# A change to a kernel

A Trainium2 kernel in Tile. Each change is traced through the code before it is run; then its result is given, and at the end why.

## The inputs

From the reference program:

~~~python
D_MODEL = 1024
BATCH = 1
SEQ = 256
DEPTH = 1
PLE_DIM = 256
N_DIFF_HEADS = 8
DIFF_HEAD_DIM = 64
DIFF_V_DIM = 2 * DIFF_HEAD_DIM
N_RET_HEADS = 4
RET_KEY_DIM = 128
RET_VAL_DIM = 2 * RET_KEY_DIM
D_FF = 4 * D_MODEL
Q_BLOCK = 128
RET_CHUNK = 128
EPS = 1e-6
DIFF_QK_W = N_DIFF_HEADS * 2 * DIFF_HEAD_DIM
DIFF_V_W = N_DIFF_HEADS * DIFF_V_DIM
RET_QK_W = N_RET_HEADS * RET_KEY_DIM
RET_V_W = N_RET_HEADS * RET_VAL_DIM
IN_SPLITS = (DIFF_QK_W, DIFF_QK_W, DIFF_V_W,
             RET_QK_W, RET_QK_W, RET_V_W, RET_V_W,
             D_MODEL, D_MODEL)
D_IN = sum(IN_SPLITS)
D_MIX = D_MODEL
MLA_HEADS = 8
MLA_NOPE = 64
MLA_ROPE = 32
MLA_V = 64
MLA_Q_RANK = 384
MLA_KV_RANK = 256
ROPE_BASE = 10000.0
MOBA_HEADS = 8
MOBA_HEAD_DIM = 64
MOBA_BLOCK = 256
MOBA_TOPK = 3
D_FF_2 = 2816
FFN_RES = 0.5
NEG_INF = -1e30
IN_SPLITS_2 = (MLA_Q_RANK, MLA_KV_RANK, MLA_ROPE,
             MOBA_HEADS * MOBA_HEAD_DIM, MOBA_HEADS * MOBA_HEAD_DIM, MOBA_HEADS * MOBA_HEAD_DIM)
def setup_inputs(seed=0):
    out = dict(first_inputs(seed))
    for name, value in second_inputs(seed + 1).items():
        if name != "x":
            out[name + "_2"] = value
    return out
def setup_inputs(seed=0):
    import zlib
    import numpy as np
    out = dict(_drawn_inputs(seed))
    spreads = {}
    factors = {'g_mix': 2.747,
     'lam_k1': 4.012,
     'lam_q2': 4.191,
     'g_diff_sub': 6.138,
     'g_ret_sub': 8.0,
     'g_mlp': 3.106,
     'g_ple': 200.0,
     'ffn1_norm_2': 6.52,
     'mix_norm_2': 6.453,
     'mla_q_norm_2': 8.0,
     'mla_kv_norm_2': 8.0,
     'ffn2_norm_2': 7.572,
     'final_norm_2': 20.45}
    for name, (base, spread) in spreads.items():
        noise = np.random.default_rng([zlib.crc32(name.encode()), seed]).standard_normal(out[name].shape)
        drawn = base * np.exp(spread * noise) if base else spread * noise
        out[name] = __import__('jax').numpy.asarray(drawn.astype(out[name].dtype))
    for name, factor in factors.items():
        out[name] = (out[name] * factor).astype(out[name].dtype)
    return out
~~~

## The kernel

This version passes the check below. Parts that the changes do not touch are left out, as marked.

~~~python
import math
from collections import deque
from contextlib import ExitStack
import numpy as np
import concourse.bacc as bacc
import concourse.bass as bass
import concourse.tile as tile
from concourse import mybir
from concourse.bass_utils import run_bass_kernel_spmd
F32 = mybir.dt.float32
F32R = mybir.dt.float32r
I32 = mybir.dt.int32
AF = mybir.ActivationFunctionType
OP = mybir.AluOpType
AX = mybir.AxisListType
S = 256
D = 1024
EPS = 1e-6
BIG = 1e32
LAM_INIT = 0.8 - 0.6 * math.exp(0.0)
SLOPES = [2.0 ** -(h + 1) for h in range(8)]
MLA_SCALE = 96.0 ** -0.5
RET_SCALE = 128.0 ** -0.5
N_RAW = 3
N_HL = 5
N_R = 12
L_PLE = 2
L_MIX = 3
L_FFN = 3
Y1 = 2
Y2 = 2
Y3 = 1
N_WARM = 6
N_L = 4
N_P = 2
N_F = 10
class Pair:
    def __init__(self, hi, lo):
        self.hi, self.lo = hi, lo
class Banks:
    def __init__(self, ps, name):
        self.tiles = [ps.tile([128, 512], F32, name=f"{name}_{b}") for b in range(2)]
    def __getitem__(self, key):
        return self.tiles[key[1]][(key[0],) + key[2:]]
class Net:
    def __init__(self, nc, tc, ctx, I, out):
        self.nc, self.tc, self.I, self.out = nc, tc, I, out
        self.sb = ctx.enter_context(tc.tile_pool(name="sb", bufs=1))
        self.tmp = ctx.enter_context(tc.tile_pool(name="tmp", bufs=2))
        self.ps = ctx.enter_context(tc.tile_pool(name="ps", bufs=1, space=bass.MemoryType.PSUM))
        ctx.enter_context(tc.manual_schedule())
        self.raw = [self.sb.tile([128, 2048], F32, name=f"raw{i}") for i in range(N_RAW)]
        self.wh = [self.sb.tile([128, 1024], F32R, name=f"wh{i}") for i in range(N_HL)]
        self.wl = [self.sb.tile([128, 1024], F32R, name=f"wl{i}") for i in range(N_HL)]
        self.rfree = deque(self.sb.tile([128, 1024], F32R, name=f"r{i}") for i in range(N_R))
        self.ffree = deque(self.sb.tile([128, 1024], F32, name=f"f{i}") for i in range(N_F))
        self.G = [Banks(self.ps, f"g{i}") for i in range(2)]
        self.B01 = Banks(self.ps, "b01")
        self.B2 = self.ps.tile([128, 512], F32, name="b2")
        self.B3 = self.ps.tile([128, 512], F32, name="b3")
        self.ng = 0
        self.nsmall = 0
        self.pieces = []
        self.units = []
        self.queue = deque()
        self.active = []
        self.wait = 0
        self.held = set()
        self.Lfree = deque(self.sb.tile([128, 2, 384], F32, name=f"L{i}") for i in range(N_L))
        self.pfree = deque(self.sb.tile([128, 2, 384], F32, name=f"pT{i}") for i in range(N_P))
    def R(self):
        self.minr = min(getattr(self, "minr", 99), len(self.rfree) - 1)
        return self.rfree.popleft()
    def Fs(self):
        self.minf = min(getattr(self, "minf", 99), len(self.ffree) - 1)
        return self.ffree.popleft()
    def freeR(self, *ts):
        self.rfree.extend(ts)
    def freeF(self, *ts):
        self.ffree.extend(ts)
    def small(self, n, dt=F32):
        self.nsmall += 1
        return self.sb.tile([128, n], dt, name=f"sm{self.nsmall}")
    def few(self, n, dt=F32):
        return self.tmp.tile([128, 8], dt, name="few", tag="few", bufs=96)[:, :n]
    def pair(self, n):
        hs = [self.R() for _ in range((n + 3) // 4)]
        ls = [self.R() for _ in range((n + 3) // 4)]
        p = Pair([hs[t // 4][:, t % 4 * 256:t % 4 * 256 + 256] for t in range(n)],
                 [ls[t // 4][:, t % 4 * 256:t % 4 * 256 + 256] for t in range(n)])
        p.slots = hs + ls
        p.hs, p.ls = hs, ls
        return p
    def mm(self, out, a, b, start, stop):
        self.nc.tensor.matmul(out, a, b, start=start, stop=stop, skip_group_check=True)
    def mm3(self, out, ah, al, bh, bl, start, stop):
        self.mm(out, ah, bh, start, False)
        self.mm(out, ah, bl, False, False)
        self.mm(out, al, bh, False, stop)
    def tr(self, out, a, n=128):
        self.nc.tensor.transpose(out, a, self.ident[:n, :n])
    def act(self, out, a, f=AF.Copy, **k):
        self.nc.scalar.activation(out, a, f, **k)
    def tt(self, out, a, b, op):
        self.nc.vector.tensor_tensor(out, a, b, op=op)
    def ts(self, out, a, s1, s2, op0, op1=None):
        if op1 is None:
            self.nc.vector.tensor_scalar(out, a, s1, None, op0=op0)
        else:
            self.nc.vector.tensor_scalar(out, a, s1, s2, op0=op0, op1=op1)
    def stt(self, out, a, s, b, op0, op1):
        self.nc.vector.scalar_tensor_tensor(out, a, s, b, op0=op0, op1=op1)
    def sub_hi(self, lo, z, hi):
        self.tt(lo, z, hi.bitcast(F32), OP.subtract)
# ... lines 115 to 138 left out
    def piece(self, parts, units):
        p = len(self.pieces)
        self.pieces.append(parts)
        for i, (off, size, u) in enumerate(units):
            u["piece"], u["off"], u["size"] = p, off, size
            u["last"] = i == len(units) - 1
            self.units.append(u)
    def dma_piece(self, p, part=None):
        if p >= len(self.pieces):
            return
        raw = self.raw[p % N_RAW]
        for src, off, a, pitch, c0, n in self.pieces[p]:
            dst = raw[:, off:off + a * pitch].rearrange("p (a b) -> p a b", b=pitch)[:, :, c0:c0 + n]
            k = slice(0, a) if part is None else slice(part * (a // 2), (part + 1) * (a // 2))
            self.nc.sync.dma_start(dst[:, k, :], src[:, k, :])
    def wsrc(self, j):
        u = self.units[j]
        n = u["size"]
        return (self.raw[u["piece"] % N_RAW][:, u["off"]:u["off"] + n],
                self.wh[j % N_HL][:, :n], self.wl[j % N_HL][:, :n])
    def split_hi(self, upto):
        while self.nhi <= min(upto, len(self.units) - 1):
            src, hi, _ = self.wsrc(self.nhi)
            self.act(hi, src)
            self.nhi += 1
    def split_lo(self, upto):
        while self.nlo <= min(upto, len(self.units) - 1):
            src, hi, lo = self.wsrc(self.nlo)
            self.sub_hi(lo, src, hi)
            u = self.units[self.nlo]
            if u["last"]:
                self.dma_piece(u["piece"] + N_RAW)
            self.nlo += 1
    @staticmethod
    def wap(w, r0, nk, c0, n):
        return w[r0:r0 + 128 * nk, c0:c0 + n].rearrange("(k p) n -> p k n", p=128)
    def unit(self, pe, pre=None, post=None):
        return {"pe": pe, "pre": pre, "post": post}
    def run_units(self):
        held = deque()
        for i, u in enumerate(self.units):
            self.at = i
# ... lines 181 to 189 left out
            if u["post"]:
                held.append(u["post"])
            while held and (self.xstat or not getattr(held[0], "scaled", False)):
                held.popleft()()
    def launch(self, gen, gap=1, when=None):
        self.queue.append((gen, gap, when, self.at + 2))
    def step(self):
        for g in list(self.active):
            try:
                next(g)
            except StopIteration:
                self.active.remove(g)
        self.wait -= 1
        while self.queue and self.wait <= 0:
# ... lines 204 to 208 left out
            next(gen)
            self.active.append(gen)
    def now(self, gen):
        self.active.append(gen)
    def want(self, *banks):
        while self.held & set(banks):
            yield
    def get(self, free):
        while not free:
            yield
        return free.popleft()
    def drain(self, cond):
        n = 0
        while not cond():
            self.at += 1
            self.step()
            n += 1
            assert n < 200, "tasks do not end"
        self.drained = getattr(self, "drained", 0) + n
    def ws_pe(self, outs, act, kts, first, last, n=512):
        def pe(hi, lo):
            js, ts = range(len(kts)), range(n // 128)
            for j, t in ([(j, t) for t in ts for j in js] if last else [(j, t) for j in js for t in ts]):
                c = slice(j * n + t * 128, j * n + t * 128 + 128)
                a, kt = act(), kts[j]
                self.mm3(outs()[t], hi[:, c], lo[:, c], a.hi[kt], a.lo[kt],
                         first and j == 0 and t % 2 == 0, last and j == len(kts) - 1)
        return pe
    def as_pe(self, outs, act, kts, n, first, last, blocks=(0, 1)):
        def pe(hi, lo):
            a = act()
            for j, kt in enumerate(kts):
                for b in blocks:
                    t = slice(b * 128, b * 128 + 128)
                    c = slice(j * n, j * n + n)
                    o = outs()[b]
                    self.mm(o, a.hi[kt][:, t], hi[:, c], first and j == 0, False)
                    self.mm(o, a.hi[kt][:, t], lo[:, c], False, False)
                    self.mm(o, a.lo[kt][:, t], hi[:, c], False, last and j == len(kts) - 1)
        return pe
    def gemm(self, w, act, c0, kind, post, kts=range(8), r0=0, pre=None, n=512, scaled=False, per=None, halves=False):
        kts = list(kts)
        st = {}
        def begin():
            if pre:
                pre()
            st["g"] = self.G[self.ng % 2]
            self.ng += 1
        def outs():
            g = st["g"]
            if kind == "ws":
                return [g[:, t // 2, t % 2 * 256:t % 2 * 256 + 256] for t in range(4)]
            return [g[:, b, :n] for b in range(2)]
        def end():
            post(st["g"])
        end.scaled = scaled
        if halves:
            for h in range(2):
                def outs2(h=h):
                    return [st["g"][:, h, t * 256:t * 256 + 256] for t in range(2)]
                def end2(h=h):
                    post(st["g"], h)
                end2.scaled = scaled
                us = []
                for i in range(2):
                    f = self.ws_pe(outs2, act, kts[4 * i:4 * i + 4], i == 0, i == 1, 256)
                    us.append((1024 * i, 1024, self.unit(f, begin if h == i == 0 else None, end2 if i else None)))
                self.piece([(self.wap(w, r0 + 128 * kts[0], 8, c0 + 256 * h, 256), 0, 8, 256, 0, 256)], us)
            return
        per = per or (2 if n > 256 else 4)
        units = []
        for i in range(0, len(kts), per):
            ks = kts[i:i + per]
            first, last = i == 0, i + per >= len(kts)
            f = (self.ws_pe(outs, act, ks, first, last) if kind == "ws"
                 else self.as_pe(outs, act, ks, n, first, last))
            units.append((ks, self.unit(f, begin if first else None, end if last else None)))
        for i in range(0, len(units), 2):
            two = units[i:i + 2]
            ks = [k for u in two for k in u[0]]
            us, off = [], 0
            for kk, u in two:
                us.append((off, len(kk) * n, u))
                off += len(kk) * n
            self.piece([(self.wap(w, r0 + 128 * ks[0], len(ks), c0, n), 0, len(ks), n, 0, n)], us)
    def prologue(self):
        nc, sb, I = self.nc, self.sb, self.I
        x = I["x"]
        xt = [self.Fs(), self.Fs()]
        def load_x(h):
            for b in range(2):
                c = slice(h * 512, h * 512 + 512)
                nc.sync.dma_start(xt[b][:, c], x[0, b * 128:b * 128 + 128, c])
# ... lines 302 to 305 left out
        rows0 = sb.tile([8, 128], F32, name="rows0")
        rows = sb.tile([62, 128], F32, name="rows")
        def load_gain(name, n, dst):
            nc.sync.dma_start(dst, bass.AP(tensor=I[name].tensor, offset=I[name].offset, ap=[[128, n], [1, 128]]))
# ... lines 310 to 325 left out
        self.ones = sb.tile([128, 128], F32, name="ones")
        nc.gpsimd.memset(self.ones, 1.0)
        self.ident = sb.tile([128, 128], F32, name="ident")
# ... lines 329 to 331 left out
        self.g = sb.tile([128, 70], F32, name="gains")
        self.rb = sb.tile([128, 256], F32, name="rb")
        self.rb1 = sb.tile([128, 256], F32, name="rb1")
        self.diag = sb.tile([128, 2, 128], F32, name="diag")
        self.acc = [sb.tile([128, 256], F32, name=f"acc{i}") for i in range(2)]
# ... lines 337 to 340 left out
        gm = self.gc("g_mix")
        banks = [self.B01[:, 0], self.B01[:, 1], self.B2, self.B3] + [self.G[1][:, i % 2, i // 2 * 256:] for i in range(4)]
        def warm(n):
            for _ in range(n):
                self.mm(self.G[0][:, 0, 0:128], self.ones, self.ones, True, True)
        def transposes(ts):
            for t in ts:
                for b in range(2):
                    self.tr(banks[t][:, b * 128:b * 128 + 128], xt[b][:, t * 128:t * 128 + 128])
        warm(4)
        transposes(range(2))
        nc.tensor.transpose(self.B3[:, 504:512], rows0, self.ident[:8, :8])
        self.act(self.g[:, 0:8], self.B3[:, 504:512])
        transposes(range(2, 4))
        transposes(range(4, 8))
        warm(N_WARM)
        self.nhi = self.nlo = 0
        for t in range(8):
# ... lines 359 to 393 left out
    def gc(self, name):
        r0 = self.gcol[name][0]
        return lambda t: self.g[:, r0 + t:r0 + t + 1]
    def rest_of_prologue(self):
        nc, sb, I = self.nc, self.sb, self.I
        s1, s2 = self.Fs(), self.Fs()
        self.dm = sb.tile([128, 384], F32, name="dm")
# ... lines 401 to 409 left out
        self.pt = sb.tile([128, 2, 256], F32, name="p_tok")
# ... lines 411 to 436 left out
        self.decay = sb.tile([128, 4, 384], F32, name="decay")
# ... lines 438 to 441 left out
    def positions(self):
        nc, sb = self.nc, self.sb
# ... lines 444 to 446 left out
        P = self.I["positions_2"]
# ... lines 448 to 451 left out
        yield
        nc.vector.tensor_copy(pq, posc)
        nc.vector.tensor_copy(pk, posr)
        self.dm2, self.mask = self.decay[:, 0, :], self.decay[:, 1, :]
        for c, k, b in ((slice(0, 128), slice(0, 128), 0), (slice(128, 384), slice(0, 256), 1)):
# ... lines 457 to 477 left out
        self.CC = sb.tile([128, 2, 32], F32, name="rope_cos")
        self.SS = sb.tile([128, 2, 32], F32, name="rope_sin")
# ... lines 480 to 487 left out
    def causal(self, t, fill):
        for c in (slice(0, 128), slice(256, 384)):
            self.nc.gpsimd.affine_select(t[:, c], t[:, c], pattern=[[-1, 128]], compare_op=OP.is_ge, fill=fill,
                                         base=0, channel_multiplier=1)
    def make_diag(self, r=None):
        r = self.r if r is None else r
        for b in range(2):
            self.ts(self.diag[:, b, :], self.ident, r[:, b:b + 1], None, OP.mult)
    def bcast(self, rb):
        self.mm(self.B3[:, 256:512], self.ones, self.diag.rearrange("p a b -> p (a b)"), True, True)
        self.act(rb, self.B3[:, 256:512])
    def mean_sq(self, a, o):
        for b in range(2):
            self.mm(o[:, b:b + 1], a[:, b * 128:b * 128 + 128], self.mean_col, True, True)
# ... lines 502 to 520 left out
    def add_up(self, a, cs):
        for i, c in enumerate(cs[1:]):
            self.nc.gpsimd.tensor_tensor(a, a if i else cs[0], c, op=OP.add)
    def chain(self, ts, weighted=False, late=2):
# ... lines 525 to 527 left out
        for _ in range(late):
            yield
        yield from self.want("B3")
        o, ms = self.B3[:, 0:4], self.few(4)
        for i in range(2 if weighted else 1):
            self.mean_sq(self.acc[i], o[:, 2 * i:2 * i + 2])
# ... lines 534 to 541 left out
        yield
        yield from self.want("B3")
        self.bcast(self.rb)
        self.xstat = True
        if weighted:
            self.make_diag(self.r1)
            yield
            yield
            yield from self.want("B3")
            self.bcast(self.rb1)
            gf = self.gc("g_final")
# ... lines 553 to 558 left out
    def xtile(self, t):
        return self.xT[t // 4][:, t % 4 * 256:t % 4 * 256 + 256]
# ... lines 561 to 574 left out
    def group_tiles(c, h=None):
        return range(4 * c, 4 * c + 4) if h is None else range(4 * c + 2 * h, 4 * c + 2 * h + 2)
    def drop_x(self):
        if self.xn.slots:
            self.freeR(*self.xn.slots)
            self.xn.slots = []
    def lo_x(self, t, g):
        self.stt(self.nx.lo[t], self.xtile(t), g(t), self.nx.hi[t].bitcast(F32), OP.mult, OP.subtract)
    def rb2(self, rb=None):
        rb = self.rb if rb is None else rb
        return rb[:, None, :].to_broadcast([128, 2, 256])
    @staticmethod
    def v2(ap):
        return ap.rearrange("p (a b) -> p a b", b=256)
    def split2(self, zs, hi, lo):
        for _ in self.split2_later(zs, hi, lo):
            pass
    def split2_later(self, zs, hi, lo):
        cs = [slice(0, 512), slice(512, 1024)]
        for z, c in zip(zs, cs):
            self.act(hi[:, c], z)
        yield
        for z, c in zip(zs, cs):
            self.sub_hi(lo[:, c], z, hi[:, c])
    def ev_rows(self, g, scale=None):
        f = self.Fs()
        for b in range(2):
            z = self.v2(f[:, b * 512:b * 512 + 512])
            if scale is None:
                self.tt(z, self.v2(g[:, b]), self.rb2(), OP.mult)
            else:
                self.stt(z, self.v2(g[:, b]), scale, self.rb2(), OP.mult, OP.mult)
        return f
    def ev_tok(self, g, f=AF.Copy):
        s = self.Fs()
        for b in range(2):
            self.act(s[:, b * 512:b * 512 + 512], g[:, b], f, scale=self.r[:, b:b + 1])
        return s
    def block1_mix(self):
        w = self.I["w_in"][0]
        X = lambda: self.xn
        self.qa, self.ka, self.va = {}, {}, {}
        def qk(dst, key, c0, scale=None):
            def post(g):
                dst[key] = self.ev_rows(g, scale)
            self.gemm(w, X, c0, "ws", post, scaled=True)
        def vv(dst, key, c0, after=None):
            def post(g):
                dst[key] = self.ev_tok(g)
                if after:
                    after()
            self.gemm(w, X, c0, "as", post, scaled=True)
# ... lines 627 to 637 left out
        def heads(i):
            def go():
                self.dY[i] = self.Fs()
                if i == 0:
                    self.ya, self.yr = self.pair(8), self.pair(8)
                for l in range(4):
                    self.launch(self.diff_head(i, l), 3)
                self.launch(self.diff_norm(i), 1, lambda: self.dn[i] == 4)
            return go
# ... lines 647 to 652 left out
        def rets():
            for c in range(2):
                self.rY[c] = self.Fs()
            for h in range(4):
                self.launch(self.ret_head(h), 2)
            self.launch(self.ret_norm(), 1, lambda: self.rn == 4 and len(self.rg) == 2)
        vv(self.ret, "v1", 4608, rets)
        def gr(c):
            def post(g):
                self.rg[c] = self.ev_tok(g, AF.Silu)
            self.gemm(w, X, 5120 + 512 * c, "as", post)
# ... lines 664 to 668 left out
        def gate(key, c0, drop=False):
            def sigmoid(f):
                self.act(f, f, AF.Sigmoid)
                yield
            def post(g):
                self.gate[key] = self.ev_rows(g)
                self.now(sigmoid(self.gate[key]))
                if drop:
                    self.drop_x()
            self.gemm(w, X, c0, "ws", post)
# ... lines 679 to 683 left out
        def post_r(c):
            def post(g):
                f = self.gate["r", c]
                for b in range(2):
                    s = slice(b * 512, b * 512 + 512)
                    self.tt(f[:, s], f[:, s], g[:, b], OP.mult)
            return post
        def post_a(c):
            def post(g):
                f, a = self.gate["r", c], self.gate["a", c]
                hi, lo = self.mix.hs[c], self.mix.ls[c]
                for b in range(2):
                    s = slice(b * 512, b * 512 + 512)
                    self.tt(a[:, s], a[:, s], g[:, b], OP.mult)
                    self.tt(a[:, s], a[:, s], f[:, s], OP.add)
                self.split2([a[:, 0:512], a[:, 512:1024]], hi, lo)
                self.freeF(f, a)
                if c == 1:
                    self.freeR(*self.ya.slots, *self.yr.slots)
            return post
        def need(cond):
            return lambda: self.drain(cond)
        for c in range(2):
            self.gemm(self.I["w_branch_ret"][0], yr, 512 * c, "ws", post_r(c), pre=need(lambda: self.rfin))
        def need_a():
            self.drain(lambda: self.dfin[0] and self.dfin[1])
            if not hasattr(self, "mix"):
                self.mix = self.pair(8)
        for c in range(2):
            self.gemm(self.I["w_branch_diff"][0], ya, 512 * c, "ws", post_a(c), pre=need_a)
        def post_o(c):
            def post(g, h=None):
                def add(t):
                    i = t % 4
                    self.tt(self.xtile(t), self.xtile(t), g[:, i // 2, i % 2 * 256:i % 2 * 256 + 256], OP.add)
                ts = self.group_tiles(c, h)
                self.new_x(ts, add, self.gc("g_mlp"))
                if ts[-1] == 7:
                    self.freeR(*self.mix.slots)
                self.now(self.chain(ts))
            return post
        for c in range(2):
            self.gemm(self.I["w_out"][0], lambda: self.mix, 512 * c, "ws", post_o(c), halves=c == 1)
    def scores(self, q, k):
        for e in range(2):
            self.mm(self.B01[:, e, 0:128], q[e][:, 0:128], k[e][:, 0:128], True, True)
        for e in range(2):
            self.mm(self.B01[:, e, 128:384], q[e][:, 128:256], k[e], True, True)
    def softmax(self, logits, L):
        logits(L)
        nm, s, rs = self.few(4), self.few(4), self.few(4)
        for b, c in ((0, slice(0, 128)), (1, slice(128, 384))):
            self.nc.vector.tensor_reduce(nm[:, 2 * b:2 * b + 2], L[:, :, c], axis=AX.X, op=OP.max, negate=True)
        yield
        for b, c in ((0, slice(0, 128)), (1, slice(128, 384))):
            for e in range(2):
                i = 2 * b + e
                self.act(L[:, e, c], L[:, e, c], AF.Exp, bias=nm[:, i:i + 1], accum_out=s[:, i:i + 1])
        yield
        self.nc.vector.reciprocal(rs, s)
        return rs
    def probsT(self, ps, src, dst):
        for i in range(3):
            self.tr(ps[:, i * 128:i * 128 + 128], src[:, i * 128:i * 128 + 128])
        self.act(dst, ps[:, 0:384])
    def values(self, o, n, pT, v):
        for qb, ks in ((0, (0,)), (1, (0, 1))):
            for kb in ks:
                t = slice(qb * 128, qb * 128 + 128) if kb == 0 else slice(256, 384)
                self.mm(o[:, qb * n:qb * n + n], pT[:, t], v(kb), kb == 0, kb == qb)
    def diff_head(self, i, l):
# ... lines 755 to 757 left out
        L = yield from self.get(self.Lfree)
        yield from self.want("B01")
        self.scores([self.qa[i][r, c] for r in rows], [self.ka[i][r, c] for r in rows])
        def logits(L):
            for e in range(2):
                self.stt(L[:, e], self.dm, -SLOPES[h], self.B01[:, e, 0:384], OP.mult, OP.add)
        rs = yield from self.softmax(logits, L)
        rl = self.few(2)
        self.ts(rl, rs[:, 1::2], self.lam[:, 0:1], None, OP.mult)
        for b, cc in ((0, slice(0, 128)), (1, slice(128, 384))):
            self.ts(L[:, 1, cc], L[:, 1, cc], rl[:, b:b + 1], None, OP.mult)
            self.stt(L[:, 0, cc], L[:, 0, cc], rs[:, 2 * b:2 * b + 1], L[:, 1, cc], OP.mult, OP.subtract)
        yield
        yield
        pT = yield from self.get(self.pfree)
        yield from self.want("B2")
        self.probsT(self.B2, L[:, 0], pT[:, 0])
        self.Lfree.append(L)
        yield
        yield from self.want("B3")
        o = self.B3[:, 0:256]
        self.values(o, 128, pT[:, 0], lambda kb: self.va[i][:, kb * 512 + l * 128:kb * 512 + l * 128 + 128])
        self.pfree.append(pT)
        Y = self.dY[i][:, c]
        self.act(Y, o)
        junk = self.tmp.tile([128, 256], F32, name="jk", tag="jk", bufs=2)
        for b in range(2):
            bs = slice(b * 128, b * 128 + 128)
            self.act(junk[:, bs], Y[:, bs], AF.Square, accum_out=self.dss[i][:, 2 * l + b:2 * l + b + 1])
        self.dn[i] += 1
    def split_rows(self, o, g, hi, lo):
        for a, gc, h in zip(o, g, hi):
            self.act(h, a, scale=gc)
        yield
        for a, gc, h, l in zip(o, g, hi, lo):
            self.stt(l, a, gc, h.bitcast(F32), OP.mult, OP.subtract)
    def diff_norm(self, i):
        self.freeF(self.qa[i], self.ka[i], self.va[i])
        ms = self.few(8)
        self.ts(ms, self.dss[i], 1.0 / 128, EPS, OP.mult, OP.add)
        r = self.rsqrt(ms, 8, self.dss[i])
        yield
        Y = self.dY[i]
        for l in range(4):
            for b in range(2):
                s = Y[:, l * 256 + b * 128:l * 256 + b * 128 + 128]
                self.ts(s, s, r[:, 2 * l + b:2 * l + b + 1], None, OP.mult)
        yield
        yield
        for p in range(2):
            yield from self.want("B2")
            self.held.add("B2")
            for l in (2 * p, 2 * p + 1):
                for b in range(2):
                    self.tr(self.B2[:, l % 2 * 256 + b * 128:l % 2 * 256 + b * 128 + 128],
                            Y[:, l * 256 + b * 128:l * 256 + b * 128 + 128])
            t = 4 * i + 2 * p
            yield from self.split_rows([self.B2[:, 0:256], self.B2[:, 256:512]], [self.gd[:, 0:1]] * 2,
                                       self.ya.hi[t:t + 2], self.ya.lo[t:t + 2])
            self.held.remove("B2")
            yield
        self.freeF(Y)
        self.dfin[i] = True
    def ret_head(self, h):
        c = slice(h * 256, h * 256 + 256)
        q, k = self.ret["q"][:, c], self.ret["k"][:, c]
        p = self.B2
        pT = yield from self.get(self.pfree)
        yield from self.want("B2")
        self.mm(p[:, 0:256], k[:, 0:128], q, True, True)
        self.mm(p[:, 256:384], k[:, 128:256], q[:, 128:256], True, True)
        self.stt(pT[:, 0], p[:, 0:384], RET_SCALE, self.decay[:, h, :], OP.mult, OP.mult)
        yield
        yield
        yield from self.want("B3")
        o = self.B3
        v = self.ret[f"v{h // 2}"]
        self.values(o, 256, pT[:, 0], lambda kb: v[:, kb * 512 + h % 2 * 256:kb * 512 + h % 2 * 256 + 256])
        self.pfree.append(pT)
        Y = self.rY[h // 2][:, h % 2 * 512:h % 2 * 512 + 512]
        self.act(Y, o)
        junk = self.tmp.tile([128, 256], F32, name="jk", tag="jk", bufs=2)
        for b in range(2):
            self.act(junk, Y[:, b * 256:b * 256 + 256], AF.Square, accum_out=self.rss[:, 2 * h + b:2 * h + b + 1])
        self.rn += 1
    def ret_norm(self):
        self.freeF(*self.ret.values())
        ms = self.few(8)
        self.ts(ms, self.rss, 1.0 / 256, EPS, OP.mult, OP.add)
        r = self.rsqrt(ms, 8, self.rss)
        yield
        def scale(h):
            for b in range(2):
                s = self.rY[h // 2][:, h % 2 * 512 + b * 256:h % 2 * 512 + b * 256 + 256]
                g = self.rg[h // 2][:, b * 512 + h % 2 * 256:b * 512 + h % 2 * 256 + 256]
                self.stt(s, s, r[:, 2 * h + b:2 * h + b + 1], g, OP.mult, OP.mult)
        scale(0)
        yield
        gr = self.gc("g_ret_sub")
        for h in range(4):
            if h < 3:
                scale(h + 1)
            yield from self.want("B3")
            self.held.add("B3")
            Y = self.rY[h // 2][:, h % 2 * 512:h % 2 * 512 + 512]
            o = [self.B3[:, j * 256:j * 256 + 256] for j in range(2)]
            for j in range(2):
                for b in range(2):
                    self.tr(o[j][:, b * 128:b * 128 + 128], Y[:, b * 256 + j * 128:b * 256 + j * 128 + 128])
            yield from self.split_rows(o, [gr(2 * h), gr(2 * h + 1)], self.yr.hi[2 * h:2 * h + 2],
                                       self.yr.lo[2 * h:2 * h + 2])
            self.held.remove("B3")
            yield
        self.freeF(*self.rY.values(), *self.rg.values())
        self.rfin = True
    def down_tiles(self):
        return [self.B01[:, t // 2, t % 2 * 256:t % 2 * 256 + 256] for t in range(4)] + \
               [(self.B2, self.B3)[t // 2][:, t % 2 * 256:t % 2 * 256 + 256] for t in range(4)]
    def down(self, w, i, r0, act, nk, first, last, post):
        for c in range(2):
            us = []
            if last and c == 1 and nk == 4:
                for h in range(2):
                    f = self.ws_pe(lambda h=h: self.down_tiles()[4 + 2 * h:6 + 2 * h], act, range(4), first, last, 256)
                    us.append((h * 1024, 1024, self.unit(f, None, lambda h=h: post(1, h))))
                self.piece([(self.wap(w, r0, nk, 512 + 256 * h, 256), 1024 * h, nk, 256, 0, 256) for h in range(2)], us)
                continue
            for j in range(0, nk, 2):
                f = self.ws_pe(lambda c=c: self.down_tiles()[4 * c:4 * c + 4], act, [j, j + 1],
                               first and j == 0, last and j + 2 == nk)
                p = (lambda c=c: post(c)) if j + 2 == nk else None
                us.append((j * 512, 1024, self.unit(f, None, p)))
            self.piece([(self.wap(w, r0, nk, 512 * c, 512), 0, nk, 512, 0, 512)], us)
    def split_free(self, f, hh):
        yield from self.split2_later([f[:, 0:512], f[:, 512:1024]], hh.hs[0], hh.ls[0])
        self.freeF(f)
# ... lines 894 to 896 left out
        def up(i):
            def post(g):
                hh = self.h[i] = self.pair(4)
                f = self.ev_rows(g)
                zs = [f[:, 0:512], f[:, 512:1024]]
                for z in zs:
                    self.stt(z, z, 0.0, z, OP.max, OP.mult)
                self.now(self.split_free(f, hh))
            self.gemm(w1, lambda: self.xn, 512 * i, "ws", post, scaled=True)
        def dn(i):
            def post(c, h=None):
                if c == 1 and h != 0:
                    self.freeR(*self.h[i].slots)
                if i == 7:
                    tiles = self.down_tiles()
                    ts = self.group_tiles(c, h)
                    self.new_x(ts, lambda t: self.tt(self.xtile(t), self.xtile(t), tiles[t], OP.add), self.gc("g_ple"))
                    self.now(self.chain(ts))
            self.down(w2, i, 512 * i, lambda: self.h[i], 4, i == 0, i == 7, post)
# ... lines 916 to 923 left out
    def also(f, g):
        def both():
            if f:
                f()
            g()
        return both
    def side_of_ffn(self):
        self.now(self.p_split())
        self.now(self.positions())
    def p_split(self):
        slot = self.R()
        self.pp = Pair([slot[:, 0:256], slot[:, 256:512]], [slot[:, 512:768], slot[:, 768:1024]])
        self.pp_slot = slot
        g = self.G[self.ng % 2]
        self.ng += 1
        for j in range(2):
            for b in range(2):
                self.tr(g[:, 0, j * 256 + b * 128:j * 256 + b * 128 + 128], self.pt[:, b, j * 128:j * 128 + 128])
        self.act(slot[:, 0:512], g[:, 0])
        yield
        self.sub_hi(slot[:, 512:1024], g[:, 0], slot[:, 0:512])
    def ple(self):
        self.pw = {}
        def post_p(c):
            def post(g):
                f = self.pw[c] = self.Fs()
                for b in range(2):
                    self.act(f[:, b * 512:b * 512 + 512], g[:, b])
                if c == 1:
                    self.freeR(self.pp_slot)
            return post
# ... lines 955 to 966 left out
                def add(t):
                    if t % 2 == 0:
                        b = t % 4 // 2
                        self.tt(sg[b], sg[b], f[:, b * 512:b * 512 + 512], OP.mult)
                        x = self.xT[c][:, b * 512:b * 512 + 512]
                        self.tt(x, x, sg[b], OP.add)
# ... lines 973 to 981 left out
    def swiglu(self, pre, g_next, final=False):
# ... lines 983 to 985 left out
        def silu(f, n=1024):
            self.act(f[:, 0:n], f[:, 0:n], AF.Silu)
            yield
            for c in range(0, n, 512):
                self.tt(self.v2(f[:, c:c + 512]), self.v2(f[:, c:c + 512]), self.rb2(), OP.mult)
        def gate(i):
            def post(g):
                f = sg[i] = self.ev_rows(g)
                self.now(silu(f))
            self.gemm(wg, lambda: self.xn, 512 * i, "ws", post, scaled=True)
        def up(i):
            def post(g):
                hh = self.h[i] = self.pair(4)
                f = sg[i]
                for b in range(2):
                    s = slice(b * 512, b * 512 + 512)
                    self.tt(f[:, s], f[:, s], g[:, b], OP.mult)
                self.now(self.split_free(f, hh))
            self.gemm(wu, lambda: self.xn, 512 * i, "ws", post)
        def both():
            st = {}
            def begin():
                st["g"] = self.G[self.ng % 2]
                self.ng += 1
            def outs():
                return [st["g"][:, t // 2, t % 2 * 256:t % 2 * 256 + 256] for t in range(4)]
            def post():
                self.now(later(st["g"]))
            def later(g):
                hh = self.h[5] = self.pair(2)
                f = self.Fs()
                self.tt(self.v2(f[:, 0:512]), self.v2(g[:, 0]), self.rb2(), OP.mult)
                yield
                yield from silu(f, 512)
                self.tt(f[:, 0:512], f[:, 0:512], g[:, 1], OP.mult)
                yield
                self.act(hh.hs[0][:, 0:512], f[:, 0:512])
                yield
                self.sub_hi(hh.ls[0][:, 0:512], f[:, 0:512], hh.hs[0][:, 0:512])
                self.freeF(f)
            for i in range(2):
                us = []
                for j in range(2):
                    k = 4 * i + 2 * j
                    f = self.ws_pe(outs, lambda: self.xn, [k, k + 1], k == 0, k == 6)
                    us.append((j * 1024, 1024, self.unit(f, begin if k == 0 else None, post if k == 6 else None)))
                self.piece([(self.wap(wg, 512 * i, 4, 2560, 256), 0, 4, 512, 0, 256),
                            (self.wap(wu, 512 * i, 4, 2560, 256), 0, 4, 512, 256, 256)], us)
# ... lines 1034 to 1037 left out
            def post(c):
                if c == 1:
                    self.freeR(*self.h[i].slots)
                if i == 5:
                    assert self.x1_done
                    tiles = self.down_tiles()
                    for ts in [range(4)] if c == 0 else [range(4, 6), range(6, 8)]:
                        self.new_x(ts, lambda t: self.stt(self.xtile(t), tiles[t], 0.5, self.xtile(t), OP.mult, OP.add),
                                   self.gc(g_next))
                        self.now(self.chain(ts, late=L_MIX))
# ... lines 1048 to 1057 left out
    def down_final(self, wd, i, nk):
        def outs(c):
            return lambda: [self.B01[:, c, :], (self.B2, self.B3)[c]]
        if i < 5:
            for c in range(2):
                us = []
                for j in range(0, nk, 2):
# ... lines 1065 to 1068 left out
                    p = (lambda: self.freeR(*self.h[i].slots)) if i < 4 and c == 1 and j + 2 == nk else None
                    us.append((j * 512, 1024, self.unit(f, None, p)))
                self.piece([(self.wap(wd, 512 * i, nk, 512 * c, 512), 0, nk, 512, 0, 512)], us)
            return
        self.put_off = [[], []]
        def fin():
            self.fss = self.small(4)
            for c in range(2):
                self.finish(0, c)
            for c in range(2):
                for f, hi, lo in self.put_off[c]:
                    f(hi, lo)
                self.finish(1, c)
# ... lines 1082 to 1084 left out
    def first_block(self, outs, i, kts, c):
        def pe(hi, lo):
            self.as_pe(outs, lambda: self.h[i], kts, 512, False, i == 5, (0,))(hi, lo)
            self.put_off[c].append((self.as_pe(outs, lambda: self.h[i], kts, 512, False, i == 5, (1,)), hi, lo))
        return pe
    def finish(self, b, c):
        f, ss = self.xtok[b], self.fss[:, 2 * b + c:2 * b + c + 1]
        cs = [slice(0, 512), slice(512, 1024)]
        s = cs[c]
        o = self.B01[:, c, :] if b == 0 else (self.B2, self.B3)[c]
        self.stt(f[:, s], o, 0.5, f[:, s], OP.mult, OP.add)
        self.act(self.xsq[:, s], f[:, s], AF.Square, accum_out=ss)
# ... lines 1097 to 1108 left out
        def put_out():
            self.stt(f[:, s], f[:, s], r, self.grow[:, s], OP.mult, OP.mult)
            self.nc.sync.dma_start(self.out[0, rows, s], f[:, s])
# ... lines 1112 to 1114 left out
    def x_tokens(self):
# ... lines 1116 to 1124 left out
        for c in range(2):
            for b in range(2):
                p = (self.B01[:, 0], self.B01[:, 1], self.B2, self.B01[:, 0])[n]
                n += 1
                yield from self.want("B01", "B2")
                for i in range(4):
                    self.tr(p[:, i * 128:i * 128 + 128], self.xtile(4 * c + i)[:, b * 128:b * 128 + 128])
# ... lines 1132 to 1134 left out
    def block2_mix(self):
        w = self.I["w_in_2"][0]
        X = lambda: self.xn
# ... lines 1138 to 1142 left out
        def post_c(c):
            def post(g):
                for b in range(2):
                    if c == 0:
                        self.cF[b] = self.Fs()
                    self.act(self.cF[b][:, c * 336:c * 336 + 336], g[:, b, 0:336])
                if c == 1:
                    self.now(self.latents())
            return post
# ... lines 1152 to 1154 left out
        def uq(i):
            def post(g):
                f = self.mla["qF", i] = self.Fs()
                for b in range(2):
                    self.act(f[:, b * 384:b * 384 + 384], g[:, b, 0:384], scale=self.rq[:, b:b + 1])
                self.now(self.rope(f))
            self.gemm(wq, lambda: self.cq, 384 * i, "as", post, kts=range(3), n=384,
                      pre=lambda: self.drain(lambda: self.latent))
        def ukv(i):
            def post(g):
# ... lines 1165 to 1167 left out
                for b in range(2):
# ... lines 1169 to 1173 left out
                    self.act(v, kv[:, :, 64:128], scale=self.rkv[:, b:b + 1])
                    self.nc.vector.tensor_copy(fk[:, :, 64:96], self.kr[:, b, None, :].to_broadcast([128, 4, 32]))
                if i == 1:
                    self.freeR(*self.cT)
# ... lines 1178 to 1180 left out
        def moba():
            for j in range(4):
                self.launch(self.attn_pair(j, "moba"))
        def post_m(key, scale):
            def post(g):
                self.m[key] = self.ev_rows(g, scale)
                if key == "k":
                    moba()
            return post
        def post_mv(g):
            self.drop_x()
            self.m["v"] = self.ev_tok(g)
# ... lines 1193 to 1203 left out
            def begin():
                if k == 0:
                    for c in range(2):
                        st[c] = self.G[self.ng % 2]
                        self.ng += 1
                self.drain(lambda: (("mla", "moba")[k // 4], k % 4) in self.adone)
            def pe(hi, lo):
                o = self.oT[k // 4]
                for t in range(8):
                    c, p = slice(t * 128, t * 128 + 128), st[t // 4][:, t % 4 // 2, t % 2 * 256:t % 2 * 256 + 256]
                    self.mm3(p, hi[:, c], lo[:, c], o.hi[k % 4], o.lo[k % 4], k == 0 and t % 2 == 0, k == 7)
            def post():
                for c in range(2):
                    self.post_o2(c, st[c])
# ... lines 1218 to 1221 left out
    def post_o2(self, c, g):
        def add(t):
            i = t % 4
            self.tt(self.xtile(t), self.xtile(t), g[:, i // 2, i % 2 * 256:i % 2 * 256 + 256], OP.add)
        for ts in [range(4)] if c == 0 else [range(4, 6), range(6, 8)]:
            self.new_x(ts, add, self.gc("ffn2_norm_2"))
            self.now(self.chain(ts, late=L_FFN))
        if c == 1:
            self.freeR(*self.oT[0].slots, *self.oT[1].slots)
            self.now(self.x_tokens())
    def latents(self):
        ss, ms = self.few(4), self.few(4)
        junk = self.Fs()
        for b in range(2):
            self.act(junk[:, 0:384], self.cF[b][:, 0:384], AF.Square, scale=self.r[:, b:b + 1], accum_out=ss[:, b:b + 1])
            self.act(junk[:, 384:640], self.cF[b][:, 384:640], AF.Square, scale=self.r[:, b:b + 1],
                     accum_out=ss[:, 2 + b:3 + b])
        yield
# ... lines 1240 to 1244 left out
        def tiles(ts, o, bank):
            yield from self.want(bank)
            self.held.add(bank)
            for t, p in zip(ts, o):
                for b in range(2):
                    self.tr(p[:, b * 128:b * 128 + 128], self.cF[b][:, t * 128:t * 128 + 128])
            yield from self.split_rows(o, [gs[t] for t in ts], [his[t] for t in ts], [los[t] for t in ts])
            self.held.remove(bank)
        yield from tiles((0, 1), [self.B2[:, 0:256], self.B2[:, 256:512]], "B2")
        self.ts(ms[:, 0:2], ss[:, 0:2], 1.0 / 384, EPS, OP.mult, OP.add)
        self.ts(ms[:, 2:4], ss[:, 2:4], 1.0 / 256, EPS, OP.mult, OP.add)
# ... lines 1256 to 1259 left out
        self.cq, self.ckv = Pair(his[:3], los[:3]), Pair(his[3:], los[3:])
        yield from tiles((2, 3), [self.B3[:, 0:256], self.B3[:, 256:512]], "B3")
        yield from tiles((4,), [self.B01[:, 0, 0:256]], "B01")
        self.latent = True
        yield
        kr = self.kr = self.sb.tile([128, 2, 32], F32, name="kr")
        t1, t2 = (junk[:, i:i + 64].rearrange("p (b c) -> p b c", c=32) for i in (0, 64))
        for b in range(2):
            self.ts(t1[:, b], self.cF[b][:, 640:672], self.r[:, b:b + 1], None, OP.mult)
# ... lines 1269 to 1271 left out
        self.tt(kr, t1, t2, OP.add)
        self.freeF(junk, *self.cF.values())
    def rope(self, f):
        t = self.tmp.tile([128, 4, 32], F32, name="rt", tag="rt")
        for b in range(2):
            v = f[:, b * 384:b * 384 + 384].rearrange("p (h c) -> p h c", c=96)
            x, x1, x2 = v[:, :, 64:96], v[:, :, 64:80], v[:, :, 80:96]
            C = self.CC[:, b, None, :].to_broadcast([128, 4, 32])
# ... lines 1280 to 1286 left out
    def attn_pair(self, j, kind):
        if kind == "mla":
            qf, kf = self.mla["qF", j // 2], self.mla["kF", j // 2]
            T = self.Fs()
            yield from self.want("B2", "B3")
            for e in range(2):
                p = (self.B2, self.B3)[e]
                for i, f in enumerate((qf, kf)):
                    for b in range(2):
# ... lines 1296 to 1303 left out
            def logits(L):
                for e in range(2):
                    self.stt(L[:, e], self.B01[:, e, 0:384], MLA_SCALE, self.mask, OP.mult, OP.add)
        else:
            c = slice(j * 256, j * 256 + 256)
# ... lines 1309 to 1311 left out
            def logits(L):
                for e in range(2):
                    self.stt(L[:, e], self.dm2, -SLOPES[2 * j + e], self.B01[:, e, 0:384], OP.mult, OP.add)
        L = yield from self.get(self.Lfree)
        yield from self.want("B01")
        self.scores(q, k)
        if kind == "mla":
            self.freeF(T)
        rs = yield from self.softmax(logits, L)
        for _ in range(Y1):
            yield
        pT = yield from self.get(self.pfree)
        while v is None:
            v = self.m.get("v")
            if v is None:
                yield
        yield from self.want("B2", "B3")
        for e in range(2):
            self.probsT((self.B2, self.B3)[e], L[:, e], pT[:, e])
        self.Lfree.append(L)
        for _ in range(Y2):
            yield
        if key not in self.oT:
            self.oT[key] = self.pair(4)
        o = self.oT[key]
        yield from self.want("B2")
        p = self.B2[:, 0:256].rearrange("p (b e d) -> p b e d", e=2, d=64)
        for b, ks in ((0, (0,)), (1, (0, 1))):
            for e in range(2):
                for kb in ks:
                    t = slice(b * 128, b * 128 + 128) if kb == 0 else slice(256, 384)
                    self.mm(p[:, b, e], pT[:, e, t], v[:, kb * 512 + j * 128 + e * 64:kb * 512 + j * 128 + e * 64 + 64],
                            b == e == kb == 0, kb == b)
        self.pfree.append(pT)
        y = self.tmp.tile([128, 256], F32, name="jk", tag="jk", bufs=2)
        self.tt(y.rearrange("p (n d) -> p n d", d=64), self.B2[:, 0:256].rearrange("p (n d) -> p n d", d=64),
                rs[:, :, None].to_broadcast([128, 4, 64]), OP.mult)
        for _ in range(Y3):
            yield
        yield from self.want("B3")
        self.held.add("B3")
        z = self.B3[:, 0:256]
        for b in range(2):
            self.tr(z[:, b * 128:b * 128 + 128], y[:, b * 128:b * 128 + 128])
        self.act(o.hi[j], z)
        yield
        self.sub_hi(o.lo[j], z, o.hi[j])
        self.held.remove("B3")
        self.adone.add((kind, j))
        if kind == "mla":
            self.mla["n"] += 1
            if self.mla["n"] == 4:
                self.freeF(self.mla["v"])
        else:
            self.nmo += 1
            if self.nmo == 4:
                self.freeF(*self.m.values())
    def build(self):
        self.oT = {}
        self.block1_mix()
        self.relu_ffn()
        self.ple()
        self.swiglu("ffn1", "mix_norm_2")
        self.block2_mix()
        self.swiglu("ffn2", None, final=True)
        self.prologue()
        self.run_units()
NAMES = [
    "x", "p", "g_mix", "w_in", "lam_q1", "lam_k1", "lam_q2", "lam_k2", "g_diff_sub", "g_ret_sub", "w_branch_diff",
    "w_branch_ret", "w_out", "g_mlp", "w_ff1", "w_ff2", "g_ple", "w_ple_gate", "w_ple", "g_final", "positions_2",
    "ffn1_norm_2", "ffn1_w_gate_2", "ffn1_w_up_2", "ffn1_w_down_2", "mix_norm_2", "w_in_2", "mla_q_norm_2",
    "mla_w_uq_2", "mla_kv_norm_2", "mla_w_ukv_2", "w_out_2", "ffn2_norm_2", "ffn2_w_gate_2", "ffn2_w_up_2",
    "ffn2_w_down_2", "final_norm_2"]
def build(nc, tc, I, out):
    with ExitStack() as ctx:
        Net(nc, tc, ctx, I, out).build()
def kernel(**inputs):
    nc = bacc.Bacc("TRN2", target_bir_lowering=False, num_devices=1)
    arrays, aps = {}, {}
    for name in NAMES:
        a = np.ascontiguousarray(inputs[name])
        arrays[f"in_{name}"] = a
        aps[name] = nc.dram_tensor(f"in_{name}", a.shape, mybir.dt.from_np(a.dtype), kind="ExternalInput").ap()
    out = nc.dram_tensor("out", (1, S, D), F32, kind="ExternalOutput").ap()
    with tile.TileContext(nc) as tc:
        build(nc, tc, aps, out)
    r = run_bass_kernel_spmd(nc, [arrays], core_ids=[0])
    return r.results[0]["out"]
~~~

## The check

Each version is built for the chip and then run in the instruction-level simulator with its race detector on. The run must end, and the outputs must be finite and agree with the reference within bounds. A version can fail by a data race, a semaphore race, a deadlock, NaN or inf, wrong values, a read of memory that it has not written, or a refusal by the build. The simulator fills memory that was never written with NaN and refuses most reads of bytes that still belong to an earlier tile. Tile gives a tile its slot at its first write; tiles of one tag take their slots in the order in which the code first writes them, while other ready work may be reordered; a deadlock over slots is found when the kernel is built.

## Change 1, to the kernel above

~~~diff
--- before.py
+++ after.py
@@ -29,8 +29,10 @@
 L_FFN = 3
 Y1 = 2
 Y2 = 2
-Y3 = 1
-N_WARM = 6
+Y3 = 2
+HD = 1
+N_Y = 2
+N_WARM = 3
 N_L = 4
 N_P = 2
 N_F = 10
@@ -67,6 +69,7 @@
         self.wait = 0
         self.held = set()
         self.Lfree = deque(self.sb.tile([128, 2, 384], F32, name=f"L{i}") for i in range(N_L))
+        self.yfree = deque(self.sb.tile([128, 256], F32, name=f"y{i}") for i in range(N_Y))
         self.pfree = deque(self.sb.tile([128, 2, 384], F32, name=f"pT{i}") for i in range(N_P))
     def R(self):
         self.minr = min(getattr(self, "minr", 99), len(self.rfree) - 1)
@@ -727,7 +730,6 @@
     def scores(self, q, k):
         for e in range(2):
             self.mm(self.B01[:, e, 0:128], q[e][:, 0:128], k[e][:, 0:128], True, True)
-        for e in range(2):
             self.mm(self.B01[:, e, 128:384], q[e][:, 128:256], k[e], True, True)
     def softmax(self, logits, L):
         logits(L)
@@ -780,7 +782,7 @@
         self.pfree.append(pT)
         Y = self.dY[i][:, c]
         self.act(Y, o)
-        junk = self.tmp.tile([128, 256], F32, name="jk", tag="jk", bufs=2)
+        junk = self.tmp.tile([128, 256], F32, name="jk", tag="jk", bufs=1)
         for b in range(2):
             bs = slice(b * 128, b * 128 + 128)
             self.act(junk[:, bs], Y[:, bs], AF.Square, accum_out=self.dss[i][:, 2 * l + b:2 * l + b + 1])
@@ -836,7 +838,7 @@
         self.pfree.append(pT)
         Y = self.rY[h // 2][:, h % 2 * 512:h % 2 * 512 + 512]
         self.act(Y, o)
-        junk = self.tmp.tile([128, 256], F32, name="jk", tag="jk", bufs=2)
+        junk = self.tmp.tile([128, 256], F32, name="jk", tag="jk", bufs=1)
         for b in range(2):
             self.act(junk, Y[:, b * 256:b * 256 + 256], AF.Square, accum_out=self.rss[:, 2 * h + b:2 * h + b + 1])
         self.rn += 1
@@ -1334,8 +1336,9 @@
         if key not in self.oT:
             self.oT[key] = self.pair(4)
         o = self.oT[key]
-        yield from self.want("B2")
-        p = self.B2[:, 0:256].rearrange("p (b e d) -> p b e d", e=2, d=64)
+        y = yield from self.get(self.yfree)
+        yield from self.want("B3")
+        p = self.B3[:, 0:256].rearrange("p (b e d) -> p b e d", e=2, d=64)
         for b, ks in ((0, (0,)), (1, (0, 1))):
             for e in range(2):
                 for kb in ks:
@@ -1343,20 +1346,23 @@
                     self.mm(p[:, b, e], pT[:, e, t], v[:, kb * 512 + j * 128 + e * 64:kb * 512 + j * 128 + e * 64 + 64],
                             b == e == kb == 0, kb == b)
         self.pfree.append(pT)
-        y = self.tmp.tile([128, 256], F32, name="jk", tag="jk", bufs=2)
-        self.tt(y.rearrange("p (n d) -> p n d", d=64), self.B2[:, 0:256].rearrange("p (n d) -> p n d", d=64),
+        self.tt(y.rearrange("p (n d) -> p n d", d=64), self.B3[:, 0:256].rearrange("p (n d) -> p n d", d=64),
                 rs[:, :, None].to_broadcast([128, 4, 64]), OP.mult)
         for _ in range(Y3):
             yield
-        yield from self.want("B3")
-        self.held.add("B3")
-        z = self.B3[:, 0:256]
+        yield from self.want("B01")
+        z = self.B01[:, 1, 0:256]
         for b in range(2):
             self.tr(z[:, b * 128:b * 128 + 128], y[:, b * 128:b * 128 + 128])
-        self.act(o.hi[j], z)
-        yield
+        self.yfree.append(y)
+        if HD:
+            self.nc.vector.tensor_copy(o.hi[j], z)
+        else:
+            self.held.add("B3")
+            self.act(o.hi[j], z)
+            yield
+            self.held.remove("B3")
         self.sub_hi(o.lo[j], z, o.hi[j])
-        self.held.remove("B3")
         self.adone.add((kind, j))
         if kind == "mla":
             self.mla["n"] += 1
~~~

### Trace

1. The diff, hunk by hunk.
 - Constants: `Y3` goes from 1 to 2; `HD = 1` and `N_Y = 2` are new; `N_WARM` goes from 6 to 3 (dummy matmuls into `G[0][:, 0, 0:128]`).
 - `Net.__init__`: `self.yfree` holds two `[128, 256]` F32 tiles `y0`, `y1` in pool `sb`.
 - `scores`: the second `for e` line goes, so each bank of `B01` gets both its matmuls before the other bank.
 - `diff_head`, `ret_head`: tag `jk` goes from `bufs=2` to `bufs=1`.
 - `attn_pair`: `y` comes from `yfree`; the values product moves from `B2[:, 0:256]` to `B3[:, 0:256]`; the final transpose moves from `B3[:, 0:256]` to `B01[:, 1, 0:256]`; the hold on "B3" goes, and `o.hi[j]` is written by `tensor_copy` on VectorE, not by `act`.

2. Warm-up. `warm(N_WARM)` issues three matmuls with start and stop both True into `G[0]`. Does anything read that result? The printed prologue puts the transposes in `B01`, `B2`, `B3` and `G[1]`, and the first matmul of a later group on `G[0]` starts with `first and j == 0`. Fewer dummies alter only the clock state.

3. Order in `scores`. For e=0: bank 0 columns 0:128 with start, then columns 128:384 with start. For e=1 the same in bank 1. Question: does the second start spoil columns 0:128? By the Trainium skill's PSUM page, `first_mm` clears bits over the bank and not data, and nothing accumulates onto 0:128 afterwards. The old order also had both starts in each bank. Columns 0:384 of each bank end with identical numbers.

4. Tag `jk` with one slot. `diff_head` allocates `junk`, and ACT writes both halves as Square outputs; nothing reads it. The next `junk` needs the previous one's accesses finished, and those are earlier ACT instructions in program order. Could a holder be waiting on something later? `junk` lives within one generator step, with no yield between its allocation and last use, so at one slot every release precedes the next first write. In `attn_pair` the old `y` was in this tag and lived across a yield; that use is gone. A one-slot tag with `y` still in it could have closed a cycle, but the removed line takes it out.

5. Space. The new tiles take 2 x 1024 bytes per partition; `jk` gives back 1024. Net growth is 1024 bytes. Other `sb` tiles lie in left-out lines, so the total cannot be formed.

6. `y` slots, by hand. Pair 0 runs `y = yield from self.get(self.yfree)`: deque length 2 to 1. Pair 1 takes the other: 0. Pair 2 yields in `get` while holding its `pT`. Can it block pairs 0 and 1? After `y` they need "B3" not held, then `Y3` yields, then "B01" not held; neither needs a `pT` or an `L`. The printed holder of "B3" and "B01" in this phase is `latents`, via `tiles`, which adds the bank, goes through `split_rows` with one yield, then removes it, and takes neither `y` nor `pT`. Pair 0 then does `self.yfree.append(y)` and pair 2 proceeds. The last pair, `moba` 3, meets the same. `drain` asserts fewer than 200 steps; each pair's yields are `Y3`=2 now against 1 plus the removed one before, so the length without a stall is the same.

7. Reuse of `y`. It goes back to the deque just after two `self.tr` lines are emitted, before PE has run them. The next owner's write is the `self.tt(y.rearrange...)` of a later pair, traced after those reads, so Tile orders the write behind them. The first write of each `y` covers all 256 columns (4 x 64), so no unwritten byte reaches `tr`.

8. Values in `B3`. The matmul with b=e=kb=0 has start, clearing the bank's bits. Then (0,1,0) without start overwrites columns 64:128; (1,0,0) overwrites and (1,0,1) adds; (1,1,0) overwrites and (1,1,1) adds. Columns 0:64, 64:128, 128:192 and 192:256 are each written. Could another generator write `B3` before the `tt` reads it? The `tt` follows in the same step with no yield, and `want("B3")` is checked just before. Other pairs' `probsT` into `B3` likewise writes and evacuates in one step. PE writes and VectorE reads of one bank are ordered by Tile's dependency tracking, so no collision is left open.

9. Is `B3` live in someone else's hands at that yield point? `latents` keeps it across a yield, but held. `chain` writes `B3[:, 0:4]` by `mean_sq`; the reads are in lines 534 to 541, left out, though the `chain` of the block before must set `xstat` before the scaled posts that run ahead of those that launch these pairs. The mla branch transposes into `B2` and `B3`; its evacuation is in left-out lines 1296 to 1303. The old code's `B3` was already written there by other pairs' `probsT`, which checks only `held`, so a value left across a yield would have needed a hold, which the new `want("B3")` honours.

10. Transpose into `B01[:, 1, 0:256]`. `Banks.__getitem__` gets key (slice, 1, slice) and returns `tiles[1][:, 0:256]`, legal. Are scores alive in bank 1? `scores` is followed by `softmax`, whose first statement is `logits(L)`, reading `B01[:, e, 0:384]` into `L` before its first yield. So at every yield a pair has nothing left in `B01`. `latents` uses `B01[:, 0, 0:256]`, a different bank, and holds it. `x_tokens` starts from `post_o2`, after `begin` has drained `adone` for every k up to 7, so all pairs are finished. The down products that use `B01` as accumulator belong to `relu_ffn` and the swiglus, before and after this phase. Bank 1 is free.

11. The lost hold. Before, "B3" was held because a yield separated `act(o.hi[j], z)` from `sub_hi`. Now `tensor_copy` and `sub_hi` follow each other with no yield, so nobody can be traced in between; the else branch is dead with `HD = 1`.

12. The new operand: `tensor_copy(o.hi[j], z)` on VectorE, PSUM F32 in, SBUF F32R out. VectorE may read PSUM by the Trainium skill. VectorE already writes F32R in `sub_hi` and in the second half of `split_rows`. Does lo still complete hi? `lo = z - hi.bitcast(F32)` subtracts whatever was stored, so hi + lo follows z for any rounding the store applies. The Trainium skill does not say how that store rounds. `sub_hi` has a single PSUM input, `z`, within the one-PSUM-input rule. The copy's result is read by the next VectorE op; the VectorE page warns that the drain does not make that safe, and Tile's dependency on `o.hi[j]` supplies the wait.

13. Readers downstream: the output product's `begin` waits on `adone`, added after `sub_hi` is traced, so both hi and lo precede the matmuls in program order.

14. Weighing. No printed line lets a bank be overwritten while live or leaves a slot cycle. Remaining doubts are the 1 KiB of SBUF against an unseen total and the unseen mla lines. The riskiest new access is the transpose into `B01[:, 1, 0:256]`; it is closed by `logits(L)` running ahead of the first yield in `softmax`. The forecast is a pass.

Verdict before the run: it passes the check (chance of passing: 86 in 100).

### Result

The version passed the check.

## Why change 1 passed

A near version deadlocked:

~~~text
DeadlockException: Deadlock detected!
Tile jk_7946 (needed by I-7947, InstTensorTensor from kernel.py::105) is waiting for a slot of tag 'jk' (without tag= or offset=, a tile's tag is its name) of pool 'tmp' (bufs=2); all of that tag's slots are held by jk_7884, jk_7938.
If the tiles on a line above must be live at the same time, raise bufs= for their tag or give some of them another tag.
  line 1396, in kernel: with tile.TileContext(nc) as tc:
~~~

From that version to this one (the hunks that bear on the fault; one other is left out):

~~~diff
--- before.py
+++ after.py
@@ -31,5 +31,7 @@
 Y2 = 2
 Y3 = 2
-N_WARM = 6
+HD = 1
+N_Y = 2
+N_WARM = 3
 N_L = 4
 N_P = 2
@@ -68,4 +70,5 @@
         self.held = set()
         self.Lfree = deque(self.sb.tile([128, 2, 384], F32, name=f"L{i}") for i in range(N_L))
+        self.yfree = deque(self.sb.tile([128, 256], F32, name=f"y{i}") for i in range(N_Y))
         self.pfree = deque(self.sb.tile([128, 2, 384], F32, name=f"pT{i}") for i in range(N_P))
     def R(self):
@@ -781,5 +783,5 @@
         Y = self.dY[i][:, c]
         self.act(Y, o)
-        junk = self.tmp.tile([128, 256], F32, name="jk", tag="jk", bufs=2)
+        junk = self.tmp.tile([128, 256], F32, name="jk", tag="jk", bufs=1)
         for b in range(2):
             bs = slice(b * 128, b * 128 + 128)
@@ -837,5 +839,5 @@
         Y = self.rY[h // 2][:, h % 2 * 512:h % 2 * 512 + 512]
         self.act(Y, o)
-        junk = self.tmp.tile([128, 256], F32, name="jk", tag="jk", bufs=2)
+        junk = self.tmp.tile([128, 256], F32, name="jk", tag="jk", bufs=1)
         for b in range(2):
             self.act(junk, Y[:, b * 256:b * 256 + 256], AF.Square, accum_out=self.rss[:, 2 * h + b:2 * h + b + 1])
@@ -1335,6 +1337,7 @@
             self.oT[key] = self.pair(4)
         o = self.oT[key]
-        yield from self.want("B2")
-        p = self.B2[:, 0:256].rearrange("p (b e d) -> p b e d", e=2, d=64)
+        y = yield from self.get(self.yfree)
+        yield from self.want("B3")
+        p = self.B3[:, 0:256].rearrange("p (b e d) -> p b e d", e=2, d=64)
         for b, ks in ((0, (0,)), (1, (0, 1))):
             for e in range(2):
@@ -1344,18 +1347,21 @@
                             b == e == kb == 0, kb == b)
         self.pfree.append(pT)
-        y = self.tmp.tile([128, 256], F32, name="jk", tag="jk", bufs=2)
-        self.tt(y.rearrange("p (n d) -> p n d", d=64), self.B2[:, 0:256].rearrange("p (n d) -> p n d", d=64),
+        self.tt(y.rearrange("p (n d) -> p n d", d=64), self.B3[:, 0:256].rearrange("p (n d) -> p n d", d=64),
                 rs[:, :, None].to_broadcast([128, 4, 64]), OP.mult)
         for _ in range(Y3):
             yield
-        yield from self.want("B3")
-        self.held.add("B3")
-        z = self.B3[:, 0:256]
+        yield from self.want("B01")
+        z = self.B01[:, 1, 0:256]
         for b in range(2):
             self.tr(z[:, b * 128:b * 128 + 128], y[:, b * 128:b * 128 + 128])
-        self.act(o.hi[j], z)
-        yield
+        self.yfree.append(y)
+        if HD:
+            self.nc.vector.tensor_copy(o.hi[j], z)
+        else:
+            self.held.add("B3")
+            self.act(o.hi[j], z)
+            yield
+            self.held.remove("B3")
         self.sub_hi(o.lo[j], z, o.hi[j])
-        self.held.remove("B3")
         self.adone.add((kind, j))
         if kind == "mla":
~~~

The easiest place to break was the life of `y`: written by `self.tt(y.rearrange...`, then read by `self.tr` only after the `Y3` yields. In the near version, `Y3 = 2` was already set and `y` was still a `jk` tile with `bufs=2`. Its message says `jk_7946`, needed by I-7947 (InstTensorTensor), waits for a slot while `jk_7884` and `jk_7938` hold both. The only tensor_tensor write to a `jk` tile in the printed code is the one to `y`, so the waiter is likely a third pair's `y`, and the holders likely two pairs whose transposes come later in the code. That the tag's slots ran out comes from the message; which pairs is not printed.

The passing version takes `y` out of the tag. `y = yield from self.get(self.yfree)` makes a third pair yield until `self.yfree.append(y)`, which stands after the loop that makes both `self.tr` calls. The wait is thus made while the code is being emitted, where other generators go on, and no write is emitted before the reads that free its tile. What is left in `jk` is `junk`, last used in the generator step that allocates it, so `bufs=1` is enough. The starting kernel had the same `jk` tile for `y` and passed with `Y3 = 1`, a shorter life.

The trace in hindsight. The forecast was right. Steps 4 and 6 decided it: step 4 says the removed `y` tile could have closed a cycle in `jk`, and step 6 walks three pairs over two `yfree` tiles and finds that neither holder needs a `pT` or an `L`. Its yield count holds: `Y3` at 2, against 1 plus the removed yield. The pass settles the space doubt of step 5 (2048 added, 1024 returned, 1024 net bytes per partition) and shows no fault in the simulator from the `B3` and `B01` moves. Step 9 rested on left-out lines of `chain` and the mla branch, and its remark about `xstat` was a guess; step 5 lacked the total. The simulator pass settles nothing about the chip.

To carry over. When a change lengthens the yields between a pooled tile's write and its last read, count how many generators can hold one at once against the tag's `bufs`. A free list taken with a yielding `get`, and refilled after the last read is emitted, keeps the next write from being emitted too early.
